# A change to a kernel

A Trainium2 kernel in raw Bass. Each change is traced through the code before it is run; then its result is given, and at the end why.

## The inputs

From the reference program:

~~~python
D_MODEL = 1024
BATCH = 1
SEQ = 512
DEPTH = 2
N_A = DEPTH // 2
N_B = DEPTH - N_A
D_FF = 2816
NORM_EPS = 1e-6
RW_HEAD_DIM = 64
RW_HEADS = D_MODEL // RW_HEAD_DIM
LORA_DECAY = 64
LORA_ICLR = 64
LORA_GATE = 160
RW_GN_EPS = 64e-5
NSA_HEADS = 16
NSA_GROUPS = 4
HEADS_PER_GROUP = NSA_HEADS // NSA_GROUPS
HEAD_DIM = D_MODEL // NSA_HEADS
L_CMP = 32
D_CMP = 16
L_SEL = 64
N_SEL = 16
WINDOW = 512
CMP_HIDDEN = 256
Q_BLK = 32
ROPE_THETA = 10000.0
FORCE_SCORE = 1e6
NEG_INF = -1e30
kernel_name = 'rwkv7_nsa_yoco_macaron'
~~~

The reference program's inputs, by name, type and shape:

~~~text
x: float32 [1, 512, 1024]
norm_ffn1: float32 [2, 1024]
ffn1_w_gate: float32 [2, 1024, 2816]
ffn1_w_up: float32 [2, 1024, 2816]
ffn1_w_down: float32 [2, 2816, 1024]
norm_mix: float32 [2, 1024]
norm_ffn2: float32 [2, 1024]
ffn2_w_gate: float32 [2, 1024, 2816]
ffn2_w_up: float32 [2, 1024, 2816]
ffn2_w_down: float32 [2, 2816, 1024]
rw_mu: float32 [1, 6, 1024]
rw_w_rkv: float32 [1, 3, 1024, 1024]
rw_w0: float32 [1, 1024]
rw_w_lora_a: float32 [1, 1024, 64]
rw_w_lora_b: float32 [1, 64, 1024]
rw_a0: float32 [1, 1024]
rw_a_lora_a: float32 [1, 1024, 64]
rw_a_lora_b: float32 [1, 64, 1024]
rw_g_lora_a: float32 [1, 1024, 160]
rw_g_lora_b: float32 [1, 160, 1024]
rw_k_k: float32 [1, 1024]
rw_k_a: float32 [1, 1024]
rw_r_k: float32 [1, 16, 64]
rw_gn_w: float32 [1, 1024]
rw_gn_b: float32 [1, 1024]
rw_w_o: float32 [1, 1024, 1024]
kv_norm: float32 [1024]
kv_w: float32 [1024, 1536]
kv_k_norm: float32 [3, 64]
cmp_pos_k: float32 [32, 64]
cmp_k_w1: float32 [2048, 256]
cmp_k_w2: float32 [256, 64]
cmp_pos_v: float32 [32, 64]
cmp_v_w1: float32 [2048, 256]
cmp_v_w2: float32 [256, 64]
nsa_w_q: float32 [1, 1024, 1072]
nsa_q_norm: float32 [1, 64]
nsa_w_o: float32 [1, 1024, 1024]
~~~

## The kernel

This version passes the check below. Parts that the changes do not touch are left out, as marked.

~~~python
from contextlib import ExitStack
import numpy as np
import concourse.bass as bass
from concourse import mybir
ALU = mybir.AluOpType
ACT = mybir.ActivationFunctionType
AX = mybir.AxisListType
F32 = mybir.dt.float32
F32R = mybir.dt.float32r
P = 128
T = 512
D = 1024
ND = D // P
F = 2816
NF = F // P
KMAX = 8
SLOTS = 4
EPS = 1e-6
GN_EPS = 64e-5
def fp(view):
    return view.bitcast(F32)
VECTORS = ["norm_ffn1", "norm_mix", "norm_ffn2", "kv_norm", "rw_mu", "rw_w0", "rw_a0", "rw_k_k", "rw_k_a",
           "rw_r_k", "rw_gn_w", "rw_gn_b"]
class Core:
    def __init__(self, nc, ctx, ins, consts):
        self.nc, self.ins, self.consts = nc, ins, consts
        sb = lambda name, shape, dt=F32: ctx.enter_context(nc.sbuf_tensor(name, shape, dt))
        self.x = sb("x_res", [P, ND, T])
        self.ones = sb("ones", [P, P])
        self.head_ones = sb("head_ones", [P, P])
        self.ident = sb("ident", [P, P])
        self.eps = sb("eps", [P, 2])
        self.row, n = {}, 0
        for name in VECTORS:
            self.row[name] = n
            n += int(np.prod(ins[name].shape)) // P
        self.rows = n
        self.vecs = sb("vecs", [P, n])
        self.zero = sb("zero", [P, 1])
        self.sq = sb("sq", [P, 2, T])
        self.sq_sum = sb("sq_sum", [P, T])
        self.raw = sb("w_raw", [P, SLOTS, KMAX, P])
        self.early = [nc.alloc_semaphore(f"early{j}") for j in range(SLOTS)]
        self.stages = 0
        self.ended = []
    def vec(self, name, index=0):
        r = self.row[name] + ND * index
        return self.vecs[:, r:r + ND]
def open_ring(core, sb):
    core.stages += 1
    core.whi = sb("w_hi", [P, SLOTS, KMAX, P], F32R)
    core.wlo = sb("w_lo", [P, SLOTS, KMAX, P], F32R)
def open_stage(core, ctx, tag, names):
    nc = core.nc
    s = {n: nc.alloc_semaphore(f"{n}_{tag}") for n in names}
    sb = lambda name, shape, dt=F32: ctx.enter_context(nc.sbuf_tensor(f"{name}_{tag}", shape, dt))
    ps = lambda name, shape: ctx.enter_context(nc.psum_tensor(f"{name}_{tag}", shape, F32))
# ... lines 58 to 62 left out
    for sem in ended:
        core.nc.release_semaphore(sem)
    return ended
def clear_ended(sp, ended):
    for sem in ended:
        sp.sem_clear(sem)
def one(i):
    return bass.ds(i, 1)
def flat(view):
    return view.rearrange("p a t -> p (a t)")
def done(unit):
    return unit + (SLOTS + 1)
# ... lines 75 to 82 stand in the diff
    k = source.shape[1]
    sp.dma_start(core.raw[:, slot, 0:k, cols or slice(0, source.shape[2])], source).then_inc(s[f"raw{slot}"], 16)
def split_unit(dve, s, core, slot, rounds, count, k, m=P, cols=None):
    nc = core.nc
    if isinstance(count, int) and count < SLOTS:
        dve.wait_ge(core.early[slot], 16 * core.stages)
    else:
        dve.wait_ge(s[f"raw{slot}"], 16 * rounds)
    dve.wait_ge(s["w_free"], count + 1)
    raw, hi, lo = (t[:, slot, 0:k, cols or slice(0, m)] for t in (core.raw, core.whi, core.wlo))
    nc.vector.tensor_copy(hi, raw).then_inc(s["w_hi"], 1)
    dve.wait_ge(s["w_hi"], count + 1)
    nc.vector.tensor_tensor(lo, raw, fp(hi), ALU.subtract).then_inc(s["w_ready"], 1)
def three_passes(core, out, slot, k, hi, lo, first, last):
    return given_passes(core, out, core.whi[:, slot, k], core.wlo[:, slot, k], hi, lo, first, last)
def given_passes(core, out, whi, wlo, hi, lo, first, last):
    nc = core.nc
    nc.tensor.matmul(out, whi, hi, start=first, stop=False)
    nc.tensor.matmul(out, whi, lo, start=False, stop=False)
    return nc.tensor.matmul(out, wlo, hi, start=False, stop=last)
NORM_SEMS = ["h_hi", "h_lo", "ms_mm", "ms", "rstd", "sq", "sq_sum"]
RING_SEMS = ["raw0", "raw1", "raw2", "raw3", "w_free", "w_hi", "w_ready"]
class Region:
    def __init__(self, core, ctx, tag, wide=(), narrow=(), early=(), over_ring=(), over_h=(), kept=None):
        self.core, self.nc, self.ctx, self.tag = core, core.nc, ctx, tag
        self.owned, self.units, self.right = {}, [], set()
        self.norms, self.halves = [], []
        self.early = self.alias(*early)
# ... lines 111 to 120 left out
        self.ring = self.signals(f"ring_{tag}", RING_SEMS)
        self.hi, self.lo = self.sb("hhi", [P, ND, T], F32R), self.sb("hlo", [P, ND, T], F32R)
        self.ms, self.rstd = self.sb("ms", [P, T]), self.sb("rstd", [P, T])
        self.gated, self.act32 = self.sb("gated", [P, T]), self.sb("act32", [P, T])
        self.gsc, self.usc = self.sb("gsc", [P, 2, T]), self.sb("usc", [P, 2, T])
        self.bank = ctx.enter_context(self.nc.psum_tensor(f"bank_{tag}", [P, 8, T], F32))
    def sb(self, name, shape, dt=F32):
        return self.ctx.enter_context(self.nc.sbuf_tensor(f"{name}_{self.tag}", shape, dt))
# ... lines 129 to 131 left out
    def signals(self, tag, names):
        s = {n: self.nc.alloc_semaphore(f"{n}_{tag}") for n in names}
        self.owned.update({f"{n}_{tag}": sem for n, sem in s.items()})
        return s
# ... lines 136 to 146 left out
    def split(self, dve, u):
        if u < len(self.units):
            _, k, m = self.units[u].shape
            split_unit(dve, self.ring, self.core, u % SLOTS, u // SLOTS, u, k, m, self.cols(u))
class Norm:
    def __init__(self, region, gain, ready=None, shared=False, last_alone=False):
        self.region, self.core, self.gain, self.ready, self.shared = region, region.core, gain, ready, shared
        self.summed = ND - 1 if last_alone else ND
        if not region.norms:
            region.norm_signals = region.signals(f"norm_{region.tag}", NORM_SEMS)
        self.s = region.norm_signals
        self.rows = ND * sum(n.gain is not None for n in region.norms)
        self.sums = sum(not n.shared for n in region.norms)
        region.norms.append(self)
    def scalar_tile(self, act, d):
        core, s, A = self.core, self.s, self.core.nc.scalar.activation
        if self.ready:
            act.wait_ge(self.ready[0], self.ready[1] + d)
        if self.gain is not None:
            A(self.region.hi[:, d], core.x[:, d], ACT.Copy, scale=self.gain[:, d:d + 1]).then_inc(s["h_hi"], 1)
        if not self.shared:
            if d >= 2:
                act.wait_ge(s["sq_sum"], ND * self.sums + d - 1)
            A(core.sq[:, d % 2], core.x[:, d], ACT.Square).then_inc(s["sq"], 1)
    def vector_tile(self, dve, d):
        if self.gain is not None:
            dve.wait_ge(self.s["h_hi"], self.rows + d + 1)
            self.core.nc.vector.scalar_tensor_tensor(out=self.region.lo[:, d], in0=self.core.x[:, d], scalar=self.gain[:, d:d + 1],
                                                     in1=fp(self.region.hi[:, d]), op0=ALU.mult, op1=ALU.subtract).then_inc(self.s["h_lo"], 1)
# ... lines 176 to 179 left out
    def pool_tile(self, pool, d):
        core, s = self.core, self.s
        if not self.shared and d < self.summed:
            pool.wait_ge(s["sq"], ND * self.sums + d + 1)
            if d:
                pool.wait_ge(s["sq_sum"], ND * self.sums + d)
            before = core.sq_sum[:] if d else core.zero[:, 0:1].to_broadcast([P, T])
            core.nc.gpsimd.tensor_tensor(core.sq_sum[:], core.sq[:, d % 2], before, ALU.add).then_inc(s["sq_sum"], 1)
    def tensor_tile(self, pe, d):
        pass
    def tensor_sum(self, pe):
        if not self.shared:
            pe.wait_ge(self.s["sq_sum"], ND * self.sums + self.summed)
            mm = self.core.nc.tensor.matmul(self.region.bank[:, 6], self.core.ones[:], self.core.sq_sum[:], start=True, stop=self.summed == ND)
            if self.summed < ND:
                pe.wait_ge(self.s["sq"], ND * self.sums + ND)
                mm = self.core.nc.tensor.matmul(self.region.bank[:, 6], self.core.ones[:], self.core.sq[:, (ND - 1) % 2], start=False, stop=True)
            mm.then_inc(self.s["ms_mm"], 1)
    def wait_root(self, eng):
        eng.wait_ge(self.s["ms"], self.sums + 1)
    def scalar_root(self, act):
        if not self.shared:
            self.wait_sum(act)
            self.core.nc.scalar.activation(self.region.ms[:], self.region.bank[:, 6], ACT.Sqrt, scale=1.0 / D,
                                           bias=self.core.eps[:, 0:1]).then_inc(self.s["ms"], 1)
    def vector_rstd(self, dve):
        if not self.shared:
            self.wait_root(dve)
            self.core.nc.vector.reciprocal(self.region.rstd[:], self.region.ms[:]).then_inc(self.s["rstd"], 1)
            dve.wait_ge(self.s["rstd"], self.sums + 1)
FFN_SEMS = ["gate", "gu_free", "x_done", "a_lo", "a_hi", "act32", "silu", "ready"]
# ... lines 211 to 218 stand in the diff
        self.s = region.half_signals
        self.rows, self.sums = NF * len(region.halves), ND * len(self.groups) * len(region.halves)
        region.halves.append(self)
        self.gate = w_gate.rearrange("(k p) f -> p k f", p=P)
        self.up = w_up.rearrange("(k p) f -> p k f", p=P)
        self.down = w_down.rearrange("(k p) d -> p k d", p=P)
        units = []
        for f0, nf in self.groups:
            for f in range(f0, f0 + nf):
                units += [w[:, :, f * P:(f + 1) * P] for w in (self.gate, self.up)]
            units += [self.down[:, f0:f0 + nf, d * P:(d + 1) * P] for d in range(ND)]
        self.base = region.take(units)
        self.first = self.base == 0
    def x_ready(self):
        return self.s["x_done"], 2 + self.sums + (len(self.groups) - 1) * ND + 1
    def sync(self, sp, between=None):
        core, ring, unit = self.core, self.region.ring, self.base
        for f0, nf in self.groups:
            skip = 1 if self.first and f0 == 0 else 0
            with sp.Fori(0, nf // 2 - skip) as i:
                for j in range(4):
                    w = self.gate if j % 2 == 0 else self.up
                    src = w[:, :, bass.ds(2 * P * i + (f0 + 2 * skip + j // 2) * P, P)]
                    load_unit(sp, ring, core, j, 4 * i + (unit + 4 * skip + j), src)
            unit += 2 * nf
            if between and f0 == 0:
                between(sp)
            with sp.Fori(0, ND // 4) as i:
                for j in range(4):
                    src = self.down[:, f0:f0 + nf, bass.ds(4 * P * i + j * P, P)]
                    load_unit(sp, ring, core, j, 4 * i + (unit + j), src)
            unit += ND
# ... lines 251 to 253 left out
    def vector(self, dve):
        core, s, region, V = self.core, self.s, self.region, self.core.nc.vector
        ring, bank = region.ring, region.bank
        split = lambda i, unit, j: split_unit(dve, ring, core, j, i + unit // 4, 4 * i + (unit + j), KMAX)
        self.norm.vector_rstd(dve)
        unit, ftile = self.base, self.rows
        for f0, nf in self.groups:
# ... lines 261 to 273 left out
            for d in range(ND):
                dve.wait_ge(ring["w_free"], done(unit + d))
                if f0 == 0:
                    self.norm.wait_row(dve, ND - 1)
                V.scalar_tensor_tensor(out=core.x[:, d], in0=bank[:, 4 + d % 2], scalar=0.5, in1=core.x[:, d],
                                       op0=ALU.mult, op1=ALU.add).then_inc(s["x_done"], 1)
                if last and d:
                    self.after.vector_tile(dve, d - 1)
                region.split(dve, unit + d + 4)
            unit += ND
        self.after.vector_tile(dve, ND - 1)
    def tensor(self, pe, between=None):
        core, s, region = self.core, self.s, self.region
        ring, bank, ahi, alo = region.ring, region.bank, region.ahi, region.alo
        unit, ftile, dtile = self.base, self.rows, self.sums
        def one_unit(i, j):
            pe.wait_ge(ring["w_ready"], done(4 * i + (unit + j)))
            if j % 2 == 0:
                pe.wait_ge(s["gu_free"], 2 * i + (ftile + j // 2 + 1))
            for k in range(ND):
                mm = three_passes(core, bank[:, 2 * (j % 2) + j // 2], j, k, region.hi[:, k], region.lo[:, k], k == 0, k == ND - 1)
            mm.then_inc(ring["w_free"], 1)
        for f0, nf in self.groups:
            if f0 == 0:
# ... lines 298 to 304 stand in the diff
                            pe.wait_ge(ring["w_ready"], done(unit + j))
                        mm = three_passes(core, bank[:, 2 * j], j, k, region.hi[:, k], region.lo[:, k], k == 0, k == ND - 1)
                        if k == ND - 1:
# ... lines 308 to 313 stand in the diff
                for j in range(4):
                    one_unit(i + 1 if f0 == 0 else i, j)
            unit += 2 * nf
            ftile += nf
            for d in range(2):
                pe.wait_ge(ring["w_ready"], done(unit + d))
                pe.wait_ge(s["x_done"], dtile + d + 1)
            for k in range(nf):
                pe.wait_ge(s["a_lo"], self.rows + f0 + k + 2)
                for d in range(2):
                    mm = three_passes(core, bank[:, 4 + d], d, k, ahi[:, k], alo[:, k], k == 0, k == nf - 1)
                    if k == nf - 1:
                        mm.then_inc(ring["w_free"], 1)
            for d in range(2, ND):
                pe.wait_ge(ring["w_ready"], done(unit + d))
# ... lines 329 to 338 left out
    def scalar(self, act):
        s, region, A = self.s, self.region, self.core.nc.scalar.activation
# ... lines 341 to 344 left out
        for f0, nf in self.groups:
            with act.Fori(0, nf // 2) as i:
                for j in range(2):
# ... lines 348 to 353 left out
                    A(flat(region.ahi[:, one(2 * i + j)]), region.act32[:], ACT.Copy).then_inc(s["a_hi"], 1)
# ... lines 355 to 357 left out
    def gpsimd(self, pool):
        s, region, G_ = self.s, self.region, self.core.nc.gpsimd
# ... lines 360 to 363 left out
        for f0, nf in self.groups:
            with pool.Fori(0, nf // 2) as i:
                for j in range(2):
# ... lines 367 to 373 left out
                    G_.tensor_tensor(flat(region.alo[:, one(2 * i + j)]), region.act32[:], flat(fp(region.ahi[:, one(2 * i + j)])),
                                     ALU.subtract).then_inc(s["a_lo"], 1)
# ... lines 376 to 379 left out
MAIN = ("r", "k", "v")
# ... lines 381 to 388 left out
class Mix:
    def __init__(self, region, tag, rkv, lora, h, extra, one_mu):
        core, ins = region.core, region.core.ins
        self.region, self.core, self.rkv, self.lora, self.h, self.one_mu = region, core, rkv, lora, h, one_mu
# ... lines 393 to 396 left out
        sources, self.units, right = [], [], []
# ... lines 398 to 424 left out
    def sync(self, sp):
        for u in range(len(self.units)):
            self.region.load(sp, self.base + u)
    def normal_tile(self, dve, d):
        core = self.core
        core.nc.vector.scalar_tensor_tensor(out=self.h[:, d, 1:T + 1], in0=core.x[:, d], scalar=core.vec("norm_mix", 0)[:, d:d + 1],
                                            in1=self.region.rstd[:], op0=ALU.mult, op1=ALU.mult).then_inc(self.s["h"], 1)
    def mixed_tile(self, dve, m):
# ... lines 433 to 435 left out
        self.core.nc.vector.scalar_tensor_tensor(out=self.slot(m), in0=self.h[:, d, 0:T], scalar=self.core.vecs[:, at:at + 1], in1=self.slot(m),
                                                 op0=ALU.mult, op1=ALU.add).then_inc(self.s["mix32"], 1)
    def low_tile(self, dve, m):
        name, d = self.tiles[m]
        hi, lo = self.pair[name]
        dve.wait_ge(self.s["mix_hi"], m + 1)
        self.core.nc.vector.tensor_tensor(lo[:, d], self.slot(m), fp(hi[:, d]), ALU.subtract).then_inc(self.s["mix_lo"], 1)
    def vector(self, dve):
# ... lines 444 to 457 left out
        for u in range(len(self.units)):
# ... lines 459 to 463 left out
            self.region.split(dve, self.base + u + 4)
    def part_tile(self, act, m):
        s, (_, d) = self.s, self.tiles[m]
        act.wait_ge(s["h"], d + 1)
        if m >= 4:
            act.wait_ge(s["mix_lo"], m - 3)
        self.core.nc.scalar.activation(self.slot(m), self.h[:, d, 1:T + 1], ACT.Copy,
                                       scale=self.one_mu[:, self.column(m):self.column(m) + 1]).then_inc(s["tmp"], 1)
    def high_tile(self, act, m):
        name, d = self.tiles[m]
        act.wait_ge(self.s["mix32"], m + 1)
# ... lines 475 to 483 stand in the diff
            if d + 1 < ND:
                self.part_tile(act, d + 1)
            self.high_tile(act, d)
        for u, (name, j) in enumerate(self.units):
            made = self.made_beside(u)
            for m in made:
                self.part_tile(act, m)
            for m in made:
                self.high_tile(act, m)
            act.wait_ge(region.ring["w_free"], done(self.base + u))
            if name in MAIN:
# ... lines 495 to 497 left out
                A(self.staged(n), region.bank[:, u % 4], ACT.Copy).then_inc(s["out"], 1)
                act.wait_ge(s["out"], u + 1)
                dst = self.rkv[MAIN.index(name)].rearrange("(e p) t -> e p t", p=P)[j]
                act.dma_start(dst, self.staged(n)).then_inc(s[f"st{n % 2}"], 16)
            else:
                act.wait_ge(s["pad"], 1)
                cols = region.cols(self.base + u)
                func = {"lw": ACT.Tanh, "la": ACT.Copy, "lg": ACT.Sigmoid}[name]
# ... lines 506 to 509 left out
    def tensor(self, pe):
        s, region = self.s, self.region
        self.norm.tensor_sum(pe)
        for k in range(ND):
            pe.wait_ge(s["mix_lo"], k + 1)
            for u in range(3):
                if k == 0:
                    pe.wait_ge(region.ring["w_ready"], done(self.base + u))
                hi, lo = self.pair["r"]
# ... lines 519 to 521 left out
        for u in range(3, len(self.units)):
            name, j = self.units[u]
            hi, lo = self.pair[name]
            pe.wait_ge(region.ring["w_ready"], done(self.base + u))
# ... lines 526 to 545 left out
NT = T // P
# ... lines 547 to 552 left out
PART = ND - 1
BEGUN = 3
def recurrence(core, tag, rkv, lora, yhi, ylo, ring_at):
    nc, ins = core.nc, core.ins
    with ExitStack() as ctx:
# ... lines 558 to 608 left out
        bank = ps("bank", [P, 8, T])
# ... lines 610 to 612 left out
        def half(b):
# ... lines 614 to 621 left out
        LAST = len(LEVELS)
        LAST = len(LEVELS)
# ... lines 624 to 630 left out
        def _(sp):
            rows = lambda c, p: rkv[c].rearrange("(e p) t -> e p t", p=P)[p]
            def first_load():
# ... lines 634 to 636 left out
                sp.dma_start(gb[:, 0], ins["rw_g_lora_b"][0][0:P, 0:P]).then_inc(s["gbl"], 16)
                sp.dma_start(gb[0:32, 1], ins["rw_g_lora_b"][0][P:P + 32, 0:P]).then_inc(s["gbl"], 16)
                for dst, name in ((center, "c_center"), (masks, "c_masks"), (merge, "c_merge")):
                    sp.dma_start(dst[:], core.consts[name]).then_inc(s["consts"], 16)
            def load(p):
# ... lines 642 to 647 left out
                sp.dma_start(wab[0:C], ins["rw_w_lora_b"][0][:, span]).then_inc(s["wab"], 16)
                sp.dma_start(wab[C:P], ins["rw_a_lora_b"][0][:, span]).then_inc(s["wab"], 16)
                at(sp, p - 1, "gp", 1)
                sp.dma_start(gb[:, 0], ins["rw_g_lora_b"][0][0:P, span]).then_inc(s["gbl"], 16)
                sp.dma_start(gb[0:32, 1], ins["rw_g_lora_b"][0][P:P + 32, span]).then_inc(s["gbl"], 16)
# ... lines 653 to 666 left out
        def _(pe):
# ... lines 668 to 739 left out
            def update(p, level):
                turned = factors(p, level)
# ... lines 742 to 746 left out
            def turned_update(p, level):
                turned = factors(p, level)
# ... lines 749 to 756 left out
            def inverse(p):
                turned = factors(p, LAST - 1)
# ... lines 759 to 809 left out
            def sources(p):
# ... lines 811 to 938 left out
        def _(act):
# ... lines 940 to 998 left out
            def turned(p, n):
# ... lines 1000 to 1098 left out
        def _(pool):
# ... lines 1100 to 1125 left out
            ones = lambda count: i64[:].rearrange("p (n c) -> p n c", n=1).to_broadcast([P, count, C])
            G.tensor_copy(blocks[:].rearrange("p l n t c -> p (l n t) c"), ones(2 * NT * len(LEVELS))).then_inc(s["filled"], 1)
# ... lines 1128 to 1138 left out
        def _(dve):
# ... lines 1140 to 1237 left out
            def sources(p):
# ... lines 1239 to 1346 left out
class Add:
    def __init__(self, region, tag, yhi, ylo, weights, given, part=0, bank=None):
        self.region, self.core, self.yhi, self.ylo = region, region.core, yhi, ylo
        self.given, self.ready, self.part, self.begun = given, given[0].shape[1], part, bank
        self.s = region.signals(tag, ["x_done"])
        w = weights.rearrange("(k p) e -> p k e", p=P)
        self.base = region.take([w[:, :, u * P:(u + 1) * P] for u in range(ND)])
    def x_ready(self):
        return self.s["x_done"], 3
    def sync(self, sp):
        for u in range(ND):
            self.region.load(sp, self.base + u)
# ... lines 1359 to 1361 left out
            dve.sem_inc(self.region.ring["w_hi"], self.ready)
            dve.sem_inc(self.region.ring["w_ready"], self.ready)
# ... lines 1364 to 1366 left out
        core, s, region = self.core, self.s, self.region
# ... lines 1368 to 1376 left out
    def tensor(self, pe):
        core, s, region = self.core, self.s, self.region
        for u in range(ND):
            pe.wait_ge(region.ring["w_ready"], done(self.base + u))
            if u >= 4 or not self.part:
                pe.wait_ge(s["x_done"], u + 1)
            for k in range(self.part if u < BEGUN else 0, ND):
                whi, wlo = (w[:, u % 4, k] for w in (self.given if u < self.ready else (core.whi, core.wlo)))
                mm = given_passes(core, self.sums(u), whi, wlo, self.yhi[:, k], self.ylo[:, k], k == 0, k == ND - 1)
            mm.then_inc(region.ring["w_free"], 1)
# ... lines 1387 to 1393 left out
KIND = G * C
N_CMP = (T - 32) // 16 + 1
CMP_LEN, CMP_STRIDE, CMP_HIDDEN = 32, 16, 256
# ... lines 1397 to 1400 left out
class Heads:
    def __init__(self, region, tag, weights, units, gains, scale, banks_ss, banks_swap):
        self.region, self.core, self.units, self.gains, self.scale = region, region.core, units, gains, scale
        self.s = region.signals(tag, HEADS_SEMS)
        w, at, sources = weights.rearrange("(k p) e -> p k e", p=P), 0, []
        for _, m, _, _ in units:
            sources.append(w[:, :, at:at + m])
            at += m
        self.base = region.take(sources)
        self.rotated = [u for u, unit in enumerate(units) if unit[0] == "rotate"]
        self.gain = region.sb(f"gain_{tag}", [P, len(gains)])
        self.cos, self.sin = region.gated, region.act32
        self.sqx, self.rs = region.gsc, region.usc
        self.p_ss = [region.bank[:, b] for b in banks_ss]
        self.p_swap = [region.bank[:, b] for b in banks_swap]
# ... lines 1416 to 1421 left out
        for dst, name in ((self.cos, "c_cos"), (self.sin, "c_sin"), (self.swap, "c_swap")):
# ... lines 1423 to 1437 left out
        self.core.nc.vector.scalar_tensor_tensor(out=self.n[:, r % self.keep], in0=self.xt[:, u % 4], scalar=self.gain[:, row:row + 1],
                                                 in1=self.rs[:, r % 2], op0=ALU.mult, op1=ALU.mult).then_inc(s["n"], 1)
# ... lines 1440 to 1443 left out
        s, V = self.s, self.core.nc.vector
# ... lines 1445 to 1447 left out
        s, V = self.s, self.core.nc.vector
# ... lines 1449 to 1454 left out
        region = self.region
# ... lines 1456 to 1465 left out
    def unit(self, pe, u, between=None):
        region = self.region
# ... lines 1468 to 1487 left out
    def square(self, act, r):
        act.wait_ge(self.s["xt"], self.rotated[r] + 1)
        if r >= 2:
            act.wait_ge(self.s["ss"], r - 1)
        self.core.nc.scalar.activation(self.sqx[:, r % 2], self.xt[:, self.rotated[r] % 4], ACT.Square).then_inc(self.s["sqx"], 1)
    def rate(self, act, r):
        s, A = self.s, self.core.nc.scalar.activation
# ... lines 1495 to 1521 left out
class Queries(Heads):
    def __init__(self, region, tag, weights, q_gain, swap):
        units = [("rotate", P, 0, ()) for d in range(ND)]
        units.append(("logits", weights.shape[1] - D, 0, ()))
        super().__init__(region, tag, weights, units, [q_gain], C ** -0.5, (4, 7), (5, 6))
        self.keep = self.slots = ND
        self.n, self.rot = region.wide[1]
        (self.xt, self.t1, self.t2), self.swap = region.narrow[1], swap
        self.sums_behind = {2: [0], 3: [1, 2], 4: [3], 5: [4], 6: [5], 7: [6]}
        self.normal_behind = {3: [0], 4: [1], 5: [2, 3], 6: [4], 7: [5]}
        self.swaps_behind = {4: [0], 5: [1], 6: [2, 3], 7: [4]}
        self.last = len(units) - 1
    def sync(self, sp, ffn):
        self.load_gains(sp)
        for u in range(len(self.units)):
            self.region.load(sp, self.base + u)
        self.load_consts(sp, ffn)
# ... lines 1539 to 1556 left out
    def tensor(self, pe):
        self.first_pair(pe)
        for u in range(2, len(self.units)):
            self.unit(pe, u, self.tensor_between if u == self.last else None)
            for r in self.sums_behind.get(u, []):
                self.head_sums(pe, r)
            for r in self.swaps_behind.get(u, []):
                self.swap_halves(pe, r)
        self.swap_halves(pe, 6)
# ... lines 1566 to 1577 left out
class SharedKv(Heads):
    def __init__(self, region, tag, kv, k_rot, v_tok, k_cmp, v_cmp, small, spare, over_src):
        ins, sb = region.core.ins, region.sb
        kinds = []
        for u in range(6 * KIND // P):
            what, half = u * P // KIND, u % (KIND // P)
# ... lines 1584 to 1592 left out
        self.turned = [u for u, unit in enumerate(kinds) if unit[0] == "turn"]
        self.kv, self.k_rot, self.v_tok, self.k_cmp, self.v_cmp = kv, k_rot, v_tok, k_cmp, v_cmp
        self.keep = self.slots = 2
        core, self.swap = region.core, spare[:, 0:P]
        self.xt, self.rot, self.tok, self.n, self.t1, self.t2, half = region.narrow[0]
# ... lines 1598 to 1606 left out
        self.src = [sb(f"src{n}", [P, G, T]) for n in range(2)]
# ... lines 1608 to 1612 left out
    def sync(self, sp, ffn, add):
        region, c, ins = self.region, self.c, self.core.ins
# ... lines 1615 to 1631 left out
        for which in range(2):
            src = self.kv[which * KIND:(which + 1) * KIND].rearrange("(g d) t -> d g t", d=C)
# ... lines 1634 to 1645 left out
    def windows(self, dve, which, span):
        c = self.c
        dve.wait_ge(c["tok"], 64)
        if which:
            dve.wait_ge(c["h1"], NH)
        for lp in span:
            src = self.src[which][:, :, 2 * lp:2 * lp + CMP_STRIDE * (N_CMP - 1) + 1:CMP_STRIDE]
            self.core.nc.vector.tensor_scalar(self.blk[lp].rearrange("p (g n) -> p g n", g=G), src,
                                              self.pos[:, which, lp:lp + 1], None, ALU.add).then_inc(c["blk"], 1)
    def vector(self, dve, following):
        s, c, V = self.s, self.c, self.core.nc.vector
        self.scale_gains(dve)
        self.norm.vector_rstd(dve)
        for u in range(len(self.units)):
            if u == 4:
                dve.wait_ge(s["early"], 64)
# ... lines 1662 to 1684 left out
        V.scalar_tensor_tensor(out=self.kc, in0=self.kraw, scalar=self.c_gain[:, 0:1], in1=self.rsc,
                               op0=ALU.mult, op1=ALU.mult).then_inc(c["kc"], 1)
# ... lines 1687 to 1698 left out
    def turn(self, pe, n):
# ... lines 1700 to 1703 left out
        mm.then_inc(c["turned"], 1)
    def tensor(self, pe):
        c, T_ = self.c, self.core.nc.tensor
        self.first_pair(pe)
        for u in range(2, len(self.units)):
# ... lines 1709 to 1718 left out
            if u == 8:
                self.norm.wait_root(pe)
                self.turn(pe, 0)
                self.hidden(pe, 0, 0)
            if u == 9:
                pe.wait_ge(c["copied"], 1)
                self.turn(pe, 1)
                self.hidden(pe, 0, 1)
        pe.wait_ge(c["copied"], 2)
# ... lines 1728 to 1733 left out
        pe.wait_ge(c["raw"], 1)
        self.turn(pe, 2)
        self.swap_halves(pe, 3)
        pe.wait_ge(c["copied"], 3)
        pe.wait_ge(c["sqc"], 1)
        T_.matmul(self.p_c[0:C, 0:NB], self.core.ones[0:C, 0:C], self.sqc, start=True, stop=True).then_inc(c["c_ss"], 1)
# ... lines 1740 to 1742 left out
    def tensor_end(self, pe):
        c = self.c
        pe.wait_ge(c["copied"], 4)
# ... lines 1746 to 1749 left out
    def keep_turned(self, act, n):
        c = self.c
        act.wait_ge(c["turned"], n + 1)
        if n >= 2:
            act.wait_ge(c["kept"], 32)
        self.core.nc.scalar.activation(self.tok[:, n % 2], self.p_c, ACT.Copy).then_inc(c["copied"], 1)
        act.wait_ge(c["copied"], n + 1)
        act.dma_start(self.units[self.turned[n]][3][0], self.tok[:, n % 2]).then_inc(c["kept"], 16)
# ... lines 1758 to 1763 left out
    def scalar(self, act, following):
        s, c, A = self.s, self.c, self.core.nc.scalar.activation
# ... lines 1766 to 1779 left out
        A(self.kraw, self.p_c[0:C, 0:NB], ACT.Copy).then_inc(c["raw"], 1)
        act.wait_ge(c["raw"], 1)
        A(self.sqc, self.kraw, ACT.Square).then_inc(c["sqc"], 1)
# ... lines 1783 to 1789 left out
        A(self.rsc, self.p_c[0:C, 0:NB], ACT.Ln, scale=1.0 / C, bias=self.core.eps[0:C, 0:1]).then_inc(c["c_ln"], 1)
        act.wait_ge(c["c_ln"], 1)
        A(self.rsc, self.rsc, ACT.Exp, scale=-0.5).then_inc(c["c_rs"], 1)
# ... lines 1793 to 1797 left out
        A(self.vc, self.p_c[0:NB, 0:C], ACT.Copy).then_inc(c["vc"], 1)
        self.finish(act)
        act.wait_ge(c["kept"], 64)
class Output:
    def __init__(self, region, ffn, out):
        self.region, self.core, self.ready, self.out = region, region.core, ffn.x_ready(), out
        self.s = region.signals("output", ["turned", "copied", "out"])
        self.tok = region.sb("tok", [P, NT, D])
        self.parts = [(0, 4), (4, 6), (6, 8)]
    def tensor_tile(self, pe, d):
        pe.wait_ge(self.ready[0], self.ready[1] + d)
        if d >= 4:
            pe.wait_ge(self.s["copied"], d - 3)
        for t in range(NT):
            mm = self.core.nc.tensor.transpose(self.region.bank[:, d % 4, t * P:(t + 1) * P], self.core.x[:, d, t * P:(t + 1) * P], self.core.ident[:])
        mm.then_inc(self.s["turned"], 1)
    def scalar_tile(self, act, d):
        act.wait_ge(self.s["turned"], d + 1)
        self.core.nc.scalar.activation(self.tok[:, :, d * P:(d + 1) * P], self.region.bank[:, d % 4].rearrange("p (t c) -> p t c", t=NT),
                                       ACT.Copy).then_inc(self.s["copied"], 1)
    def vector_tile(self, dve, d):
        pass
    def pool_tile(self, pool, d):
        pass
    def sync(self, sp):
        dst = self.out.rearrange("b (t p) d -> p t (b d)", p=P)
        for lo, hi in self.parts:
            sp.wait_ge(self.s["copied"], hi)
            sp.dma_start(dst[:, :, lo * P:hi * P], self.tok[:, :, lo * P:hi * P]).then_inc(self.s["out"], 16)
        sp.wait_ge(self.s["out"], 16 * len(self.parts))
# ... lines 1828 to 1843 stand in the diff
            src = core.ins[name]
            src = src.rearrange(f"{axes} -> ({axes})") if len(shape) > 1 else src
            src = src.rearrange("(r p) -> r p", p=P)
# ... lines 1847 to 1856 stand in the diff
        V.memset(core.zero[:], 0.0).then_inc(s["filled"], 1)
# ... lines 1858 to 1904 stand in the diff
            norm.pool_tile(pool, d)
def opening(core, weights, tag, gain, rkv, lora, ahead):
    with ExitStack() as ctx:
        sb = lambda name, shape, dt=F32: (f"{name}", shape, dt)
        region = Region(core, ctx, tag, early=[sb("tok", [P, NT, D]), sb("rows", [P, 2, P])])
# ... lines 1910 to 1916 stand in the diff
        ffn.after = mix.norm = Norm(region, None, ffn.x_ready(), last_alone=True)
        block = ctx.enter_context(core.nc.Block())
        @block.tensor
# ... lines 1920 to 1926 stand in the diff
            entry.sync(sp)
            ffn.sync(sp)
            mix.sync(sp)
            sp.wait_ge(region.ring["w_ready"], done(len(region.units) - 1))
            load_ahead(sp, core, ahead)
        @block.vector
        def _(dve):
            dve.sem_inc(region.ring["w_ready"], SLOTS)
# ... lines 1935 to 1940 stand in the diff
            entry.scalar(act, ffn.norm)
            ffn.scalar(act)
            mix.scalar(act)
        @block.gpsimd
        def _(pool):
            entry.gpsimd(pool, ffn.norm)
            ffn.gpsimd(pool)
    end_stage(core, region.owned)
def middle(core, tag, yhi, ylo, given, bank, lora, w_o, ffn_a, gain_a, kv_out, kv_gain, ffn_b, gain_b, w_q, q_gain, gain_q, ahead):
    with ExitStack() as ctx:
        row = lambda n, *shape: (n, [P, *shape], F32)
        row_r = lambda n, *shape: (n, [P, *shape], F32R)
        loads = lambda g: [row(f"kk{g}", 2, T), row(f"vv{g}", 2, NT, C), row(f"kc{g}", N_CMP), (f"vc{g}", [N_CMP, C], F32)]
        region = Region(core, ctx, tag,
                        wide=[[row(f"w1{n}", NL, CMP_HIDDEN) for n in range(2)], [row("qn", ND, T), row("qrot", ND, T)]],
                        narrow=[[row("kxt", 4, T), row("krot", 2, T), row("ktok", 2, T), row("kn", 2, T), row("kt1", 2, T),
                                 row("kt2", 2, T), row("kblk", 2 * T)], [row("qxt", 4, T), row("qt1", 2, T), row("qt2", 2, T)],
                                [row("below", 8, T), row_r("q20", 4, T), *loads(1), row("gates", NT, 48)],
                                [row_r("o_whi", 2, KMAX, P), row("between", 4, T), row_r("o_wlo", 2, KMAX, P)]],
# ... lines 1960 to 1962 left out
        over_src = [row_r("khi0", 2, T), row_r("klo0", 2, T), *loads(0), row("causal", P), row("cmp_neg", NT, N_CMP), row("has_block", 1),
                    ("ident16", [P, P], mybir.dt.bfloat16), ("causal16", [P, P], mybir.dt.bfloat16)]
        add = Add(region, f"{tag}_o", yhi, ylo, w_o, given, part=PART, bank=bank)
        one_ = Ffn(region, *ffn_a)
# ... lines 1967 to 1969 left out
        add.after = one_.norm = Norm(region, gain_a, add.x_ready())
        one_.after = shared.norm = Norm(region, kv_gain, one_.x_ready())
        two.norm = Norm(region, gain_b, shared=True)
        two.after = heads.norm = Norm(region, gain_q, two.x_ready())
# ... lines 1974 to 1977 left out
        def _(pe):
            pe.sem_inc(region.ring["w_free"], SLOTS)
# ... lines 1980 to 1986 left out
        def _(sp):
# ... lines 1988 to 1991 left out
            def between(sp):
# ... lines 1993 to 2000 left out
            sp.wait_ge(region.ring["w_ready"], done(len(region.units) - 1))
# ... lines 2002 to 2005 left out
        def _(dve):
            dve.sem_inc(region.ring["w_ready"], SLOTS)
# ... lines 2008 to 2032 left out
def closing(core, tag, yhi, ylo, given, w_o, weights, gain, out):
    with ExitStack() as ctx:
        region = Region(core, ctx, tag, kept=[P, 2 * ND, T])
        add = Add(region, f"{tag}_o", yhi, ylo, w_o, given)
        ffn = Ffn(region, *weights)
        add.after = ffn.norm = Norm(region, gain, add.x_ready())
        ffn.after = output = Output(region, ffn, out)
# ... lines 2040 to 2042 left out
        def _(pe):
            pe.sem_inc(region.ring["w_free"], SLOTS)
# ... lines 2045 to 2053 left out
        def _(dve):
            dve.sem_inc(region.ring["w_ready"], SLOTS)
# ... lines 2056 to 2068 left out
    units = []
# ... lines 2070 to 2085 left out
class Attend:
    def __init__(self, region, tag, heads, shared, small):
        self.region, self.core, self.nc, self.heads, self.bank = region, region.core, region.core.nc, heads, region.bank
        self.s = region.signals(tag, ATTENTION_SEMS)
        self.k_rot, self.v_tok, self.k_cmp, self.v_cmp = shared.k_rot, shared.v_tok, shared.k_cmp, shared.v_cmp
        self.yhi, self.ylo = region.over_ring
        q21, khi1, klo1, self.probs, self.pt = region.over_h
        khi0, klo0, kk0, vv0, kc0, vc0, self.causal, self.cmp_neg, self.has_block, self.ident16, self.causal16 = shared.over_src
        _, q20, kk1, vv1, kc1, vc1, self.gates = region.narrow[2]
        self.q2, self.khi, self.klo, self.kk, self.vv, self.kc, self.vc = \
            (q20, q21), (khi0, khi1), (klo0, klo1), (kk0, kk1), (vv0, vv1), (kc0, kc1), (vc0, vc1)
        self.glog = heads.xt[0:48, heads.last % 4]
        at, n = [0], NT * N_CMP
        def take(count):
            at[0] += count
            return small[:, at[0] - count:at[0]]
        self.masked = take(2 * n).rearrange("p (a t n) -> p a t n", a=2, t=NT)
        self.nmax, self.sums, self.rcp = (take(8 * NT).rearrange("p (a t) -> p a t", a=8) for _ in range(3))
# ... lines 2104 to 2106 left out
    def load_masks(self, sp):
        for dst, name in ((self.cmp_neg, "c_cmp_neg"), (self.causal, "c_causal"), (self.has_block, "c_has_block")):
            sp.dma_start(dst[:], self.core.consts[name]).then_inc(self.s["masks"], 16)
    def load(self, sp, n):
# ... lines 2111 to 2119 left out
        src = self.v_cmp.rearrange("(n k) d -> n k d", k=N_CMP)[n]
        sp.dma_start(self.vc[g][:], src).then_inc(s[f"v_in{g}"], 16)
        for b in range(2):
            src = self.v_tok.rearrange("(b e) p (t x d) -> b x e p t d", b=2, x=2, d=C)[b][g][i]
            sp.dma_start(self.vv[g][:, b], src).then_inc(s[f"v_in{g}"], 16)
# ... lines 2125 to 2134 left out
    def turned(self, k):
# ... lines 2136 to 2161 left out
        nc, bank = self.nc, self.bank
# ... lines 2163 to 2196 left out
    def tensor(self, pe):
        for k in range(2):
            self.scores(pe, k)
        self.turn_gates(pe)
        self.heads.swap_halves(pe, ND - 1)
        for k in range(2, AHEAD):
            self.scores(pe, k)
        for k in range(len(UNITS) + WEIGH_AFTER):
            self.scores(pe, k + AHEAD)
            if k < len(UNITS):
                self.turn(pe, k)
            for group, (_, second) in enumerate(GROUPS):
                if second + WEIGH_AFTER == k:
                    self.weigh(pe, group)
    def exps(self, act, k):
        s, A = self.s, self.nc.scalar.activation
# ... lines 2213 to 2225 left out
        s, A = self.s, self.nc.scalar.activation
# ... lines 2227 to 2229 left out
        rows, m = (slice(0, N_CMP), T) if kind == "cmp" else (slice(0, P), (t + 1) * P)
# ... lines 2231 to 2236 left out
        self.nc.scalar.activation(self.glog, self.glog, ACT.Tanh, scale=0.5).then_inc(self.s["sig"], 1)
# ... lines 2238 to 2258 left out
        unit.tensor_tensor(self.klo[g][:], self.kk[g][:], fp(self.khi[g][:]), ALU.subtract).then_inc(s["split"], 1)
# ... lines 2260 to 2267 left out
            unit.tensor_tensor(self.q2[g][other, h], self.heads.rot[own, d], fp(self.q2[g][own, h]), ALU.subtract).then_inc(s["split"], 1)
# ... lines 2269 to 2282 left out
        s, g, V = self.s, n % 2, self.nc.vector
        dve.wait_ge(s["rounded"], 5 * n + piece + 1)
        if piece == 0:
            V.tensor_tensor(self.klo[g][:], self.kk[g][:], fp(self.khi[g][:]), ALU.subtract).then_inc(s["split"], 1)
# ... lines 2287 to 2289 left out
        V.tensor_tensor(self.q2[g][other, h], self.heads.rot[own, d], fp(self.q2[g][own, h]), ALU.subtract).then_inc(s["split"], 1)
# ... lines 2291 to 2324 left out
    def scale(self, dve, k):
# ... lines 2326 to 2368 left out
def program(nc, ins, consts, out):
    with ExitStack() as ctx:
# ... lines 2371 to 2378 left out
        with ExitStack() as held:
# ... lines 2380 to 2382 left out
            with ExitStack() as output:
                yhi, ylo = (output.enter_context(nc.sbuf_tensor(n, [P, ND, T], F32R)) for n in ("y_hi", "y_lo"))
# ... lines 2385 to 2389 left out
def constants():
# ... lines 2391 to 2393 left out
    between = lambda n: (row // (2 * n) == col // (2 * n)) & ((row // n) % 2 == 1) & ((col // n) % 2 == 0)
# ... lines 2395 to 2401 left out
    half = C // 2
# ... lines 2403 to 2429 left out
~~~

## The check

Each version is built for the chip and then run in the instruction-level simulator with its race detector on. The run must end, and the outputs must be finite and agree with the reference within bounds. A version can fail by a data race, a semaphore race, a deadlock, NaN or inf, wrong values, a read of memory that it has not written, or a refusal by the build. The simulator fills memory that was never written with NaN and refuses most reads of bytes that still belong to an earlier tile.

## Change 1, to the kernel above

~~~diff
--- before.py
+++ after.py
@@ -75,8 +75,8 @@
 def first_units(weights):
     w = weights.rearrange("(k p) e -> p k e", p=P)
     return [w[:, :, j * P:(j + 1) * P] for j in range(SLOTS)]
-def load_ahead(sp, core, sources):
-    for j, source in enumerate(sources):
+def load_ahead(sp, core, sources, first=0):
+    for j, source in enumerate(sources, first):
         sp.dma_start(core.raw[:, j, 0:source.shape[1], 0:source.shape[2]], source).then_inc(core.early[j], 16)
 def load_unit(sp, s, core, slot, count, source, cols=None):
     sp.wait_ge(s["w_ready"], count + 1)
@@ -211,8 +211,8 @@
 def ffn_first_units(w_gate, w_up):
     return [first_units(w)[j // 2] for j, w in enumerate((w_gate, w_up, w_gate, w_up))]
 class Ffn:
-    def __init__(self, region, w_gate, w_up, w_down):
-        self.region, self.core = region, region.core
+    def __init__(self, region, w_gate, w_up, w_down, sum_behind=False):
+        self.region, self.core, self.sum_behind = region, region.core, sum_behind
         self.groups = [(f0, min(KMAX, NF - f0)) for f0 in range(0, NF, KMAX)]
         if not region.halves:
             region.half_signals = region.signals(f"half_{region.tag}", FFN_SEMS)
@@ -298,7 +298,7 @@
                 pe.wait_ge(s["gu_free"], self.rows + 1)
                 for k in range(ND):
                     self.norm.wait_row(pe, k)
-                    if k == 5:
+                    if k == 5 and not self.sum_behind:
                         self.norm.tensor_sum(pe)
                     for j in range(2):
                         if k == 0:
@@ -308,6 +308,8 @@
                             mm.then_inc(ring["w_free"], 1)
                 if between:
                     between(pe)
+                if self.sum_behind:
+                    self.norm.tensor_sum(pe)
                 one_unit(0, 2)
                 one_unit(0, 3)
             with pe.Fori(0, nf // 2 - (f0 == 0)) as i:
@@ -475,9 +477,11 @@
         self.core.nc.scalar.activation(self.pair[name][0][:, d], self.slot(m), ACT.Copy).then_inc(self.s["mix_hi"], 1)
     def scalar(self, act):
         s, region, A = self.s, self.region, self.core.nc.scalar.activation
+        A(region.ms[:, 0:1], self.core.ones[:, 0:1], ACT.Ln).then_inc(s["ln"], 1)
+        act.wait_ge(s["ln"], 1)
         self.norm.wait_sum(act)
         A(region.ms[:], region.bank[:, 6], ACT.Ln, scale=1.0 / D, bias=self.core.eps[:, 0:1]).then_inc(s["ln"], 1)
-        act.wait_ge(s["ln"], 1)
+        act.wait_ge(s["ln"], 2)
         A(region.rstd[:], region.ms[:], ACT.Exp, scale=-0.5).then_inc(s["rstd"], 1)
         self.part_tile(act, 0)
         for d in range(ND):
@@ -1828,16 +1832,14 @@
 class Entry:
     def __init__(self, region, tag, tok, rows, one_mu):
         self.region, self.core, self.tok, self.rows, self.one_mu = region, region.core, tok, rows, one_mu
-        self.s = region.signals(tag, ["const", "rows", "x", "rows_turned", "vecs", "turned", "copied", "filled"])
+        self.s = region.signals(tag, ["const", "ident", "gain_rows", "rows", "x0", "x1", "rows_turned", "vecs", "turned", "copied", "filled"])
         self.loads = 0
         for name in VECTORS:
             r = self.core.row[name]
             self.loads += 1 + (r < P < r + int(np.prod(self.core.ins[name].shape)) // P)
-    def sync(self, sp):
+    def load_rows(self, sp, names, signal):
         core, s = self.core, self.s
-        for dst, name in ((core.ident, "c_ident"), (core.head_ones, "c_head_ones")):
-            sp.dma_start(dst[:], core.consts[name]).then_inc(s["const"], 16)
-        for name in VECTORS:
+        for name in names:
             shape = core.ins[name].shape
             n, r = int(np.prod(shape)) // P, core.row[name]
             axes = " ".join("abcd"[:len(shape)])
@@ -1847,10 +1849,18 @@
             for tile in range(2):
                 lo, hi = max(r, tile * P), min(r + n, tile * P + P)
                 if lo < hi:
-                    sp.dma_start(self.rows[lo - tile * P:hi - tile * P, tile], src[lo - r:hi - r]).then_inc(s["rows"], 16)
-        load_ahead(sp, core, self.region.units[0:SLOTS])
+                    sp.dma_start(self.rows[lo - tile * P:hi - tile * P, tile], src[lo - r:hi - r]).then_inc(s[signal], 16)
+    def sync(self, sp):
+        core, s = self.core, self.s
+        sp.dma_start(core.ident[:], core.consts["c_ident"]).then_inc(s["ident"], 16)
+        self.load_rows(sp, VECTORS[:1], "gain_rows")
+        units = self.region.units[0:SLOTS]
+        load_ahead(sp, core, units[:2])
+        sp.dma_start(core.head_ones[:], core.consts["c_head_ones"]).then_inc(s["const"], 16)
+        self.load_rows(sp, VECTORS[1:], "rows")
+        load_ahead(sp, core, units[2:], 2)
     def vector(self, dve, norm):
-        core, s, V = self.core, self.s, self.core.nc.vector
+        core, s, V, ring = self.core, self.s, self.core.nc.vector, self.region.ring
         V.memset(core.ones[:], 1.0)
         V.memset(core.eps[:, 0:1], EPS)
         V.memset(core.eps[:, 1:2], GN_EPS)
@@ -1858,47 +1868,90 @@
         def residual(d):
             dve.wait_ge(s["turned"], d + 1)
             V.tensor_copy(core.x[:, d], self.region.bank[:, 4 + d % 4]).then_inc(s["copied"], 1)
-        residual(0)
-        residual(1)
-        self.region.split(dve, 0)
-        self.region.split(dve, 1)
-        dve.wait_ge(s["vecs"], 2)
-        for d in range(ND):
-            if d + 2 < ND:
-                residual(d + 2)
+        def low_part(d):
+            dve.wait_ge(s["vecs"], 1)
             dve.wait_ge(s["copied"], d + 1)
             norm.vector_tile(dve, d)
+        def rest_of_weights(u):
+            dve.wait_ge(ring["w_hi"], u + 1)
+            V.tensor_tensor(core.wlo[:, u], core.raw[:, u], fp(core.whi[:, u]), ALU.subtract).then_inc(ring["w_ready"], 1)
+        residual(0)
+        low_part(0)
+        residual(1)
+        rest_of_weights(0)
+        low_part(1)
+        residual(2)
+        rest_of_weights(1)
+        low_part(2)
+        for d in range(3, ND):
+            residual(d)
+            low_part(d)
         self.region.split(dve, 2)
         self.region.split(dve, 3)
+    def one_minus_mu(self, dve):
+        core = self.core
+        dve.wait_ge(self.s["vecs"], 3)
         r = core.row["rw_mu"]
-        V.tensor_scalar(self.one_mu[:], core.vecs[:, r:r + 6 * ND], -1.0, 1.0, ALU.mult, ALU.add)
+        core.nc.vector.tensor_scalar(self.one_mu[:], core.vecs[:, r:r + 6 * ND], -1.0, 1.0, ALU.mult, ALU.add)
     def tensor(self, pe):
         core, s, bank = self.core, self.s, self.region.bank
-        pe.wait_ge(s["filled"], 1)
-        pe.wait_ge(s["const"], 32)
-        pe.wait_ge(s["rows"], 16 * self.loads)
-        for tile, n in enumerate((P, core.rows - P)):
-            mm = core.nc.tensor.transpose(bank[:, tile, 0:n], self.rows[0:n, tile], core.ident[0:n, 0:n])
-        mm.then_inc(s["rows_turned"], 1)
-        pe.wait_ge(s["x"], 16 * NT)
+        pe.wait_ge(s["ident"], 16)
+        pe.wait_ge(s["gain_rows"], 16)
+        n = int(np.prod(core.ins[VECTORS[0]].shape)) // P
+        core.nc.tensor.transpose(bank[:, 3, 0:n], self.rows[0:n, 0], core.ident[0:n, 0:n]).then_inc(s["rows_turned"], 1)
         for d in range(ND):
+            pe.wait_ge(s[f"x{d // 4}"], 16)
             if d >= 4:
                 pe.wait_ge(s["copied"], d - 3)
+                pe.wait_ge(self.region.norm_signals["h_hi"], d - 3)
             for t in range(NT):
                 mm = core.nc.tensor.transpose(bank[:, 4 + d % 4, t * P:(t + 1) * P], self.tok[:, t, d * P:(d + 1) * P], core.ident[:])
             mm.then_inc(s["turned"], 1)
-        pe.wait_ge(s["vecs"], 2)
+    def tensor_rows(self, pe):
+        core, s, bank = self.core, self.s, self.region.bank
+        pe.wait_ge(s["const"], 16)
+        pe.wait_ge(s["filled"], 1)
+        pe.wait_ge(s["rows"], 16 * (self.loads - 1))
+        pe.wait_ge(s["vecs"], 1)
+        for tile, n in enumerate((P, core.rows - P)):
+            mm = core.nc.tensor.transpose(bank[:, 3, tile * P:tile * P + n], self.rows[0:n, tile], core.ident[0:n, 0:n])
+        mm.then_inc(s["rows_turned"], 1)
+        pe.wait_ge(s["vecs"], 3)
     def scalar(self, act, norm):
-        core, s = self.core, self.s
-        for t in range(NT):
-            act.dma_start(self.tok[:, t], core.ins["x"].rearrange("b (t p) d -> t p (b d)", p=P)[t]).then_inc(s["x"], 16)
+        core, s, A, ring, bank = self.core, self.s, self.core.nc.scalar.activation, self.region.ring, self.region.bank
+        x = core.ins["x"].rearrange("b (t p) d -> p t (b d)", p=P)
+        for h in range(2):
+            half = slice(h * D // 2, (h + 1) * D // 2)
+            act.dma_start(self.tok[:, :, half], x[:, :, half]).then_inc(s[f"x{h}"], 16)
+        n = int(np.prod(core.ins[VECTORS[0]].shape)) // P
+        def high_part(d):
+            act.wait_ge(s["turned"], d + 1)
+            A(self.region.hi[:, d], bank[:, 4 + d % 4], ACT.Copy, scale=norm.gain[:, d:d + 1]).then_inc(norm.s["h_hi"], 1)
+        def square(d):
+            act.wait_ge(s["copied"], d + 1)
+            if d >= 2:
+                act.wait_ge(norm.s["sq_sum"], d - 1)
+            A(core.sq[:, d % 2], core.x[:, d], ACT.Square).then_inc(norm.s["sq"], 1)
+        def round_weights(u):
+            act.wait_ge(core.early[u], 16 * core.stages)
+            A(flat(core.whi[:, u]), flat(core.raw[:, u]), ACT.Copy).then_inc(ring["w_hi"], 1)
         act.wait_ge(s["rows_turned"], 1)
+        A(core.vecs[:, 0:n], bank[:, 3, 0:n], ACT.Copy).then_inc(s["vecs"], 1)
+        act.wait_ge(s["vecs"], 1)
+        high_part(0)
+        high_part(1)
+        round_weights(0)
+        high_part(2)
+        round_weights(1)
+        high_part(3)
+        for d in range(4, ND):
+            square(d - 4)
+            high_part(d)
+        for d in range(ND - 4, ND):
+            square(d)
+        act.wait_ge(s["rows_turned"], 2)
         for tile, n in enumerate((P, core.rows - P)):
-            core.nc.scalar.activation(core.vecs[:, tile * P:tile * P + n], self.region.bank[:, tile, 0:n], ACT.Copy).then_inc(s["vecs"], 1)
-        act.wait_ge(s["vecs"], 2)
-        act.wait_ge(s["filled"], 1)
-        for d in range(ND):
-            norm.scalar_tile(act, d)
+            A(core.vecs[:, tile * P:tile * P + n], bank[:, 3, tile * P:tile * P + n], ACT.Copy).then_inc(s["vecs"], 1)
     def gpsimd(self, pool, norm):
         pool.wait_ge(self.s["filled"], 1)
         for d in range(ND):
@@ -1910,7 +1963,7 @@
         h = region.sb("h", [P, ND, T + 1])
         extra = region.sb("mhi", [P, ND, T], F32R), region.sb("mlo", [P, ND, T], F32R)
         one_mu = region.sb("one_mu", [P, 6 * ND])
-        ffn = Ffn(region, *weights)
+        ffn = Ffn(region, *weights, sum_behind=True)
         mix = Mix(region, f"{tag}_x", rkv, lora, h, extra, one_mu)
         entry = Entry(region, f"{tag}_e", *region.early, one_mu)
         ffn.norm = Norm(region, gain, (entry.s["copied"], 1))
@@ -1920,7 +1973,7 @@
         def _(pe):
             pe.sem_inc(region.ring["w_free"], SLOTS)
             entry.tensor(pe)
-            ffn.tensor(pe)
+            ffn.tensor(pe, between=entry.tensor_rows)
             mix.tensor(pe)
         @block.sync
         def _(sp):
@@ -1935,6 +1988,7 @@
             ffn.credit(dve)
             entry.vector(dve, ffn.norm)
             ffn.vector(dve)
+            entry.one_minus_mu(dve)
             mix.vector(dve)
         @block.scalar
         def _(act):
~~~

### Trace

1. Hunks in order.
- `load_ahead` gains `first`; touches `core.raw` slots and `core.early[j]`.
- `Ffn` gains `sum_behind`. When it is set, `tensor_sum` (bank 6, `sq_sum`, `ms_mm`) moves from k == 5 to behind `between`.
- `Mix.scalar` adds an Ln of `core.ones[:, 0:1]` into `region.ms[:, 0:1]`; the `ln` counts become 1 and 2.
- `Entry` signals: new `ident`, `gain_rows`, `x0`, `x1`. The loads are split and reordered.
- `Entry.vector`: weight units 0 and 1 get only their low part on DVE. `one_minus_mu` moves behind the FFN.
- `Entry.tensor`: gain rows are transposed into bank 3 first, then x into banks 4 to 7. `tensor_rows` does the other vectors in bank 3, as `between`.
- `Entry.scalar`: two x DMAs. ACT makes `hi` from PSUM, squares from `core.x`, rounds `whi` 0 and 1, then copies all of `vecs`.
- `opening` passes the new flag and calls.

2. `load_ahead(sp, core, units[2:], 2)` enumerates j = 2, 3, so it fills raw slots 2 and 3 and raises `early[2]` and `early[3]`. Units 0 and 1 raise `early[0]` and `early[1]`. Each gets one 16, and `core.stages` is 1 here. The later `load_ahead` stands behind the last `w_ready` wait. Closed.

3. DMA counts. `VECTORS[0]` starts at row 0 and its DEPTH * D / 128 = 16 rows lie in tile 0. That is one DMA, so `gain_rows` reaches 16. `self.loads` counts one per vector plus one per straddle of row 128, and the rest is `self.loads - 1`. `const` now carries only head_ones and is awaited at 16. Each `x{h}` has one DMA; d = 0..3 reads columns 0..511 behind `x0`, and d = 4..7 reads the other half behind `x1`. All waits are for full counts, as the DMA page requires.

4. Weights 0 and 1. ACT waits `early[u]` for 16 and copies `raw[:, u]` to `whi[:, u]`. Both are [128, 8, 128], and gate and up units fill all eight k. `w_hi` becomes 1, then 2. DVE waits `w_hi` for 1 and 2, writes `wlo` and raises `w_ready` from 4 to 5 and 6. `split(dve, 2)` then raises `w_hi` to 3 and waits for 3. Could ACT's and DVE's increments substitute for each other? DVE issues its own only after seeing 2, so no. SP's unit 4 waits `w_ready` for 5, behind both readers of raw slot 0. PE waits `done(0)` = 5 and `done(1)` = 6. The order is closed, with F32R written by an ACT Copy as `region.ahi` already is.

5. x tiles. PE writes banks 4, 5, 6, 7 for d = 0..3. For d = 4 it waits `copied` for 1 and `h_hi` for 1; for d = 7 it waits for 4 of each. Both readers of a bank are therefore finished before PE overwrites it. DVE's `vector_tile(d)` waits `h_hi` for d + 1 and `copied` for d + 1 before reading `hi` and `core.x`.

6. Do the two readers of a bank collide? DVE has `dve.wait_ge(s["turned"], d + 1)` and a `tensor_copy` from bank 4 + d % 4. ACT's `high_part` has the same `turned` wait and reads the same bank. At d = 0 both may begin on bank 4 together. Nothing orders them. The Trainium skill's page on PSUM says that ScalarE and VectorE reads of one bank and quadrant at once raise a collision on the chip and can return wrong data. As a memory dependency two reads are no race, because neither changes bytes. Whether the simulator's detector takes two reads as a bank conflict cannot be told from the code. This stays open as the main risk.

7. Squares and pool. ACT order is high 0, 1, weights 0, high 2, weights 1, high 3, then square(d - 4) and high(d) for d = 4..7, then squares 4..7. square(2) waits `sq_sum` for 1; square(7) waits for 6, so slot 7 % 2 = 1 has been summed for d = 5. Pool's tile d waits `sq` for d + 1. The counts match.

8. Deadlock hunt. DVE low_part(2) needs `h_hi` 3; ACT's high_part(2) precedes round_weights(1), whose load SP issues early. DVE's residual(4) needs `turned` 5, and PE needs `copied` 1 and `h_hi` 1 for it. After the squares ACT waits `rows_turned` for 2. PE reaches that in `tensor_rows`, behind units 0 and 1, which need h tiles and `w_ready` 5 and 6 only. PE then waits `vecs` for 3, which ACT gives next, and `tensor_sum` waits `sq_sum` for 8. DVE's splits 2 and 3 need none of that. No cycle appears in the printed lines.

9. Bank 3. The gain transpose writes 16 columns; ACT copies them and raises `vecs` to 1, which PE awaits before transposing again. The two later transposes use columns 0..127 and from 128. The first FFN pair uses banks 0 and 2, and `one_unit(0, 3)` writes bank 3 only behind `vecs` 3. Closed.

10. Is the second write of `vecs[:, 0:128]` racing with gain readers? It waits `rows_turned` 2. PE issues that behind `wait_row` for k = 0..7. The body of `wait_row` is left out; its use before reading `hi` and `lo` row k requires it to follow `h_lo`. DVE's last gain read is then complete, and so is ACT's through `h_hi`. The values rewritten are the same rows transposed again.

11. `tensor_sum` into bank 6: its last readers are residual(6) and high_part(6). PE has passed row 7, so both are done. `core.ones` is written before `filled`, which PE awaits in `tensor_rows`; ACT gets it through `rows_turned` 2. The dropped ACT wait on `filled` is thus covered for eps, ones and the Mix warming Ln too.

12. `rows` is read later than before, inside the FFN's beginning. It is an aliased early buffer, and the lines that lay it out (111 to 120) are left out. `ahi`, `alo`, `gsc` and `usc` writes come from FFN work. ACT starts its FFN behind `rows_turned` 2. DVE's rstd waits for the root of a sum that PE issues after `tensor_rows`. No printed line puts `hi` or `lo` over `rows`, so this does not show a fault.

13. Mix warming: Ln(1) = 0 goes into `ms[:, 0]`, the wait is for 1, then the full Ln raises `ln` to 2 and is awaited. The earlier reader of `ms` is the FFN's reciprocal, long before the FFN's final x tiles. The ACT lines tying the two are left out, but its gated input depends on DVE work after rstd. `one_minus_mu` waits `vecs` for 3 and precedes `normal_tile` on DVE. ACT's `part_tile` waits `h`, so `one_mu` is written first, just as the memsets ahead of `filled` rely on DVE's queue being FIFO.

14. Weighing. Counts, slots, bank reuse and progress all close. The riskiest new access is ACT's read of banks 4 to 7 beside DVE's read. Against PE overwrites it is closed by `pe.wait_ge(self.region.norm_signals["h_hi"], d - 3)`. Against DVE it is an unordered pair of reads, a hazard on the chip but no conflict of data. The forecast is a pass, with a bank conflict report as the one substantial alternative.

Verdict before the run: it passes the check (chance of passing: 63 in 100).

### Result

The version failed with a data race.

~~~text
PsumBankConflict: PSUM bank conflict (core 0): Activation READ(bank_a) and the earlier DVE READ(bank_a) both use PSUM bank 4, partitions 0-31, and nothing orders them: the earlier instruction is DVE instruction #5 and engine Activation is only synchronized with DVE instructions through #0.
Prior Instruction I-2262 : DVE TensorCopy wait:S[turned_a_e]>=1 out=[dt.float32@x_res_set:[[4096, 128], [1, 512]]] in=[dt.float32@bank_a_set+2048:[[4096, 128], [1, 512]]]  update:S[copied_a_e]++1
Current Instruction I-3007 : ACT Activation wait:S[turned_a_e]>=1 out=[dt.float32r@hhi_a_set:[[4096, 128], [1, 512]]] in=[dt.float32@bank_a_set+2048:[[4096, 128], [1, 512]], 0, dt.float32@vecs_set:[[160, 128], [1, 1]], 0] func=ActivationFunctionType.Copy  update:S[h_hi_norm_a]++1
~~~

## Trying a fix

Step 6 found this: I-2262 is `residual(0)`'s copy and I-3007 is `high_part(0)`, both reading `bank_a` bank 4 behind only `turned_a_e` >= 1. `high_part(d)` must wait for `copied` at d + 1, which orders every tile's pair of reads and keeps the PSUM source.

~~~diff
--- before.py
+++ after.py
@@ -1926,5 +1926,5 @@
         n = int(np.prod(core.ins[VECTORS[0]].shape)) // P
         def high_part(d):
-            act.wait_ge(s["turned"], d + 1)
+            act.wait_ge(s["copied"], d + 1)
             A(self.region.hi[:, d], bank[:, 4 + d % 4], ACT.Copy, scale=norm.gain[:, d:d + 1]).then_inc(norm.s["h_hi"], 1)
         def square(d):
~~~

`copied` at d + 1 follows DVE's read of that bank, and PE's `h_hi` wait puts ACT's read before the next overwrite. DVE runs `residual(d)` before each `low_part(d)`, and `residual(1)` and `residual(2)` precede the two weight waits, so no cycle appears. The remaining risk is a second fault hidden behind the first, in the aliased `rows` or a left-out wait; a pass is clearly more likely. Chance of passing: 83 in 100.

The patched version passed the check.

The pass confirms that `copied` at d + 1 supplies the missing order; the patched version was not run on a chip. It cures the fault and gives up the overlap of the two reads of a tile. "behind only" is too narrow: ACT also waits `vecs` for 1, which does not order it against DVE's copy. "must" is too strong: DVE's copy waiting for `h_hi` would also order the pair. No hunk was tested alone.

## Why change 1 failed

The deciding rule comes from the message and the Trainium skill's PSUM page: two engines on one bank and 32-partition quadrant must be ordered, reads against reads included. Before the change DVE was the tile's lone PSUM reader; ACT's `scalar_tile` read `core.x` behind `copied`.

A chip is exposed too where the two reads meet in time: that page measured ScalarE and VectorE reads colliding, mostly with wrong data. The failed version was not run on a chip.

The trace in hindsight. Step 6 found the exact place and then left it open: "As a memory dependency two reads are no race, because neither changes bytes", and "cannot be told from the code". The first sentence is true of bytes, but the rule goes by bank and quadrant. The page it cited counts reads against reads, and both `turned` waits were printed. Step 14 weighed bytes again with "no conflict of data", and its forecast of a pass was false.

Step 5 closed only the guard of PE's overwrite against the two readers, which holds but says nothing between the readers. The patched version still rests on that guard, since ACT goes on reading the bank.

Two smaller slips did not decide. Step 1's "the other vectors" is too narrow: `tensor_rows` transposes the gain rows again too, as step 10 says. Step 8's "only" misses the printed wait on `gu_free` ahead of units 0 and 1.

To carry over. When a change lets a second engine use a PSUM bank in the same 32-partition quadrant, look for an order between the two engines' accesses themselves. A common wait on the producer does not give one, and unordered accesses by two engines to one bank and quadrant conflict even when both are reads.
